# Shortening the end of the last block: split final normalisation and store, earlier activation-table load, extra TensorE work before the last groups

A Trainium2 kernel in raw Bass, reviewed for correctness before it was run.

## The reference

~~~python
import jax, jax.numpy as jnp
from jax import lax
import numpy as np
D_MODEL = 1024
BATCH = 1
SEQ = 1024
DEPTH = 1
CHUNK = 64
N_META = 16
HEAD_DIM = 64
SB_HEADS = 8
SWA_HEADS = 8
SWA_KV_HEADS = 2
SWA_GROUP = SWA_HEADS // SWA_KV_HEADS
SB_WIDTH = SB_HEADS * HEAD_DIM
SWA_WIDTH = SWA_HEADS * HEAD_DIM
SWA_KV_WIDTH = SWA_KV_HEADS * HEAD_DIM
MIX_WIDTH = SB_WIDTH + SWA_WIDTH
IN_WIDTH = 3 * SB_WIDTH + SWA_WIDTH + 2 * SWA_KV_WIDTH
IN_SPLITS = (SB_WIDTH, 2 * SB_WIDTH, 3 * SB_WIDTH, 3 * SB_WIDTH + SWA_WIDTH,
             3 * SB_WIDTH + SWA_WIDTH + SWA_KV_WIDTH)
SB_BLOCK = 128
WINDOW = 128
WINDOW_CHUNKS = WINDOW // CHUNK
ROPE_THETA = 10000.0
PEER_HEADS = 8
PEER_N_KEYS = 128
PEER_N_EXPERTS = PEER_N_KEYS * PEER_N_KEYS
PEER_KEY_DIM = 128
PEER_HALF = PEER_KEY_DIM // 2
PEER_TOPK = 16
PEER_TOKEN_BLOCK = 128
RMS_EPS = 1e-6
kernel_name = 'hybrid_stickbreak_swa_sink_peer_block'
def rmsnorm(x, gain):
    xf = x.astype(jnp.float32)
    y = xf * lax.rsqrt(jnp.mean(xf * xf, axis=-1, keepdims=True) + RMS_EPS)
    return (y * gain.astype(jnp.float32)).astype(x.dtype)
def rope(x, pos):
    half = HEAD_DIM // 2
    inv_freq = ROPE_THETA ** (-jnp.arange(half, dtype=jnp.float32) / half)
    ang = pos.astype(jnp.float32)[:, None] * inv_freq[None, :]
    cos = jnp.cos(ang)[None, :, None, :]
    sin = jnp.sin(ang)[None, :, None, :]
    xf = x.astype(jnp.float32)
    x1, x2 = xf[..., :half], xf[..., half:]
    return jnp.concatenate([x1 * cos - x2 * sin, x2 * cos + x1 * sin], axis=-1).astype(x.dtype)
def stick_breaking_attention(q, k, v):
    L = q.shape[2]
    n_blk = -(-L // SB_BLOCK)
    pad = n_blk * SB_BLOCK - L
    padw = ((0, 0), (0, 0), (0, pad), (0, 0))
    q, k, v = jnp.pad(q, padw), jnp.pad(k, padw), jnp.pad(v, padw)
    scale = HEAD_DIM ** -0.5
    outs = []
    for i in range(n_blk):
        kv_len = (i + 1) * SB_BLOCK
        q_i = q[:, :, i * SB_BLOCK:kv_len]
        k_i, v_i = k[:, :, :kv_len], v[:, :, :kv_len]
        z = jnp.einsum('bhqd,bhkd->bhqk', q_i, k_i).astype(jnp.float32) * scale
        t_idx = i * SB_BLOCK + jnp.arange(SB_BLOCK)
        s_idx = jnp.arange(kv_len)
        mask = s_idx[None, :] < t_idx[:, None]
        log_fail = jnp.where(mask, -jax.nn.softplus(z), 0.0)
        later_fail = lax.cumsum(log_fail, axis=3, reverse=True) - log_fail
        w = jnp.where(mask, jnp.exp(jax.nn.log_sigmoid(z) + later_fail), 0.0)
        outs.append(jnp.einsum('bhqk,bhkd->bhqd', w.astype(v.dtype), v_i))
    return jnp.concatenate(outs, axis=2)[:, :, :L]
def _sink_attend(qx, kx, vx, mask, sink):
    s = jnp.einsum('bcqkgd,bcskd->bckgqs', qx, kx).astype(jnp.float32) * (HEAD_DIM ** -0.5)
    s = jnp.where(mask[None, :, None, None, None, :], s, -jnp.inf)
    sk = jnp.broadcast_to(sink[None, None, :, :, None, None], s.shape[:-1] + (1,))
    p = jax.nn.softmax(jnp.concatenate([s, sk], axis=-1), axis=-1)[..., :-1]
    return jnp.einsum('bckgqs,bcskd->bcqkgd', p.astype(vx.dtype), vx)
def sliding_window_sink_attention(q, k, v, sinks):
    B, L = q.shape[0], q.shape[1]
    n_real = L - N_META
    nc = n_real // CHUNK
    n_prev = WINDOW_CHUNKS - 1
    sink = sinks.astype(jnp.float32).reshape(SWA_KV_HEADS, SWA_GROUP)
    qg = q.reshape(B, L, SWA_KV_HEADS, SWA_GROUP, HEAD_DIM)
    o_meta = _sink_attend(qg[:, None, :N_META], k[:, None, :N_META], v[:, None, :N_META],
                          jnp.ones((1, N_META), dtype=bool), sink)
    o_meta = o_meta.reshape(B, N_META, SWA_WIDTH)
    qr = qg[:, N_META:].reshape(B, nc, CHUNK, SWA_KV_HEADS, SWA_GROUP, HEAD_DIM)
    def band(t):
        tc = t[:, N_META:].reshape(B, nc, CHUNK, SWA_KV_HEADS, HEAD_DIM)
        tp = jnp.pad(tc, ((0, 0), (n_prev, 0), (0, 0), (0, 0), (0, 0)))
        win = jnp.concatenate([tp[:, j:j + nc] for j in range(WINDOW_CHUNKS)], axis=2)
        meta = jnp.broadcast_to(t[:, None, :N_META], (B, nc, N_META, SWA_KV_HEADS, HEAD_DIM))
        return jnp.concatenate([meta, win], axis=2)
    offset = jnp.repeat(jnp.arange(WINDOW_CHUNKS) - n_prev, CHUNK)
    valid = (jnp.arange(nc)[:, None] + offset[None, :]) >= 0
    mask = jnp.concatenate([jnp.ones((nc, N_META), dtype=bool), valid], axis=1)
    o_real = _sink_attend(qr, band(k), band(v), mask, sink).reshape(B, n_real, SWA_WIDTH)
    return jnp.concatenate([o_meta, o_real], axis=1)
def hybrid_mixer(h, ln, w_in, sb_norm, swa_norm, sinks, w_out):
    B, L = h.shape[0], h.shape[1]
    xn = rmsnorm(h, ln)
    proj = xn @ w_in
    qa, ka, va, qb, kb, vb = jnp.split(proj, IN_SPLITS, axis=-1)
    heads_a = lambda t: t.reshape(B, L, SB_HEADS, HEAD_DIM).transpose(0, 2, 1, 3)
    o_a = stick_breaking_attention(heads_a(qa), heads_a(ka), heads_a(va))
    o_a = o_a.transpose(0, 2, 1, 3).reshape(B, L, SB_WIDTH)
    pos = jnp.arange(L)
    qb = rope(qb.reshape(B, L, SWA_HEADS, HEAD_DIM), pos)
    kb = rope(kb.reshape(B, L, SWA_KV_HEADS, HEAD_DIM), pos)
    vb = vb.reshape(B, L, SWA_KV_HEADS, HEAD_DIM)
    o_b = sliding_window_sink_attention(qb, kb, vb, sinks)
    o = jnp.concatenate([rmsnorm(o_a, sb_norm), rmsnorm(o_b, swa_norm)], axis=-1)
    return o @ w_out
def peer_ffn(x, w_query, sub_keys, expert_u, expert_v):
    B, S, D = x.shape
    T = B * S
    n_blk = -(-T // PEER_TOKEN_BLOCK)
    t = jnp.pad(x.reshape(T, D), ((0, n_blk * PEER_TOKEN_BLOCK - T), (0, 0)))
    t = t.reshape(n_blk, PEER_TOKEN_BLOCK, D)
    def block(tb):
        q = (tb @ w_query).reshape(PEER_TOKEN_BLOCK, PEER_HEADS, 2, PEER_HALF)
        s = jnp.einsum('thpd,hpnd->thpn', q, sub_keys)
        s1, i1 = lax.top_k(s[:, :, 0], PEER_TOPK)
        s2, i2 = lax.top_k(s[:, :, 1], PEER_TOPK)
        cand_s = (s1[..., :, None] + s2[..., None, :]).reshape(PEER_TOKEN_BLOCK, PEER_HEADS, PEER_TOPK * PEER_TOPK)
        cand_i = (i1[..., :, None] * PEER_N_KEYS + i2[..., None, :]).reshape(PEER_TOKEN_BLOCK, PEER_HEADS, PEER_TOPK * PEER_TOPK)
        top_s, pos = lax.top_k(cand_s, PEER_TOPK)
        idx = jnp.take_along_axis(cand_i, pos, axis=-1)
        g = jax.nn.softmax(top_s.astype(jnp.float32), axis=-1)
        u = expert_u[idx]
        act = jax.nn.gelu(jnp.einsum('thkd,td->thk', u, tb).astype(jnp.float32), approximate=False)
        coef = (g * act).astype(tb.dtype)
        return jnp.einsum('thk,thkd->td', coef, expert_v[idx])
    out = lax.map(block, t).reshape(n_blk * PEER_TOKEN_BLOCK, D)[:T]
    return out.reshape(B, S, D)
def setup_inputs(seed: int = 0) -> dict:
    key = jax.random.key(seed)
    ks = jax.random.split(key, 16)
    f32 = jnp.float32
    nrm = lambda k, shape, s: jax.random.normal(k, shape, f32) * s
    return {
        'x': nrm(ks[0], (BATCH, SEQ, D_MODEL), 1.0),
        'meta_tokens': nrm(ks[1], (N_META, D_MODEL), 1.0),
        'ln_mix': 1.0 + nrm(ks[2], (DEPTH, D_MODEL), 0.02),
        'w_in': nrm(ks[3], (DEPTH, D_MODEL, IN_WIDTH), D_MODEL ** -0.5),
        'sb_out_norm': 1.0 + nrm(ks[4], (DEPTH, SB_WIDTH), 0.02),
        'swa_out_norm': 1.0 + nrm(ks[5], (DEPTH, SWA_WIDTH), 0.02),
        'sinks': nrm(ks[6], (DEPTH, SWA_HEADS), 0.5),
        'w_out': nrm(ks[7], (DEPTH, MIX_WIDTH, D_MODEL), MIX_WIDTH ** -0.5),
        'ln_ffn': 1.0 + nrm(ks[8], (DEPTH, D_MODEL), 0.02),
        'peer_query': nrm(ks[9], (DEPTH, D_MODEL, PEER_HEADS * PEER_KEY_DIM), D_MODEL ** -0.5),
        'peer_sub_keys': nrm(ks[10], (DEPTH, PEER_HEADS, 2, PEER_N_KEYS, PEER_HALF), PEER_HALF ** -0.5),
        'expert_u': nrm(ks[11], (DEPTH, PEER_N_EXPERTS, D_MODEL), D_MODEL ** -0.5),
        'expert_v': nrm(ks[12], (DEPTH, PEER_N_EXPERTS, D_MODEL), 0.1),
        'final_norm': 1.0 + nrm(ks[13], (D_MODEL,), 0.02),
    }
def reference(x, meta_tokens, ln_mix, w_in, sb_out_norm, swa_out_norm, sinks, w_out,
              ln_ffn, peer_query, peer_sub_keys, expert_u, expert_v, final_norm):
    b = x.shape[0]
    meta = jnp.broadcast_to(meta_tokens.astype(x.dtype)[None], (b, N_META, D_MODEL))
    h = jnp.concatenate([meta, x], axis=1)
    for layer in range(DEPTH):
        h = h + hybrid_mixer(h, ln_mix[layer], w_in[layer], sb_out_norm[layer],
                             swa_out_norm[layer], sinks[layer], w_out[layer])
        if layer == DEPTH - 1:
            h = h[:, N_META:]
        h = h + peer_ffn(rmsnorm(h, ln_ffn[layer]), peer_query[layer], peer_sub_keys[layer],
                         expert_u[layer], expert_v[layer])
    return rmsnorm(h, final_norm)
_drawn_inputs = setup_inputs
def setup_inputs(seed=0):
    import zlib
    import numpy as np
    out = dict(_drawn_inputs(seed))
    spreads = {}
    factors = {'sb_out_norm': 17.387,
     'swa_out_norm': 16.875,
     'sinks': 8.0,
     'ln_ffn': 30.244,
     'final_norm': 7.559}
    for name, (base, spread) in spreads.items():
        noise = np.random.default_rng([zlib.crc32(name.encode()), seed]).standard_normal(out[name].shape)
        drawn = base * np.exp(spread * noise) if base else spread * noise
        out[name] = __import__('jax').numpy.asarray(drawn.astype(out[name].dtype))
    for name, factor in factors.items():
        out[name] = (out[name] * factor).astype(out[name].dtype)
    return out
~~~

## The kernel before

This version passed the check below.

Parts that the change does not touch are left out, as marked.

~~~python
from contextlib import ExitStack
import numpy as np
import concourse.bass as bass
from concourse import mybir
F32 = mybir.dt.float32
U32 = mybir.dt.uint32
ALU = mybir.AluOpType
ACT = mybir.ActivationFunctionType
AX = mybir.AxisListType
P = 128
D = 1024
SEQ = 1024
META = 16
HD = 64
HEADS = 8
PAIRS = HEADS // 2
DC = D // P
NT = SEQ // P
L = SEQ + META
QKW = 3 * P
VW = HEADS * HD + P
CHUNK = 64
WIN = META + 3 * CHUNK
PREV = META + CHUNK
KCOLS = META + CHUNK + SEQ
EPS = 1e-6
QSCALE = HD ** -0.5
NKEYS = 128
NEXP = NKEYS * NKEYS
TOPK = 16
PH = 8
K = PH * TOPK
NEG = -1e30
NB = 9
GRP = 2
NG = K // GRP
HALF = P // GRP
SEGS = []
# ... lines 39 to 43 left out
NC = _at
GW = 2 * P
# ... lines 46 to 49 left out
FIRST_UNITS = [(p, j) for c in (0, 2) for j in (1, 0, NT) for p in (c, c + 1)]
FIRST_AT = 12
LATE = {0: (1, group_units(1, 4)), 1: (2, group_units(2, 2)), 3: (3, group_units(3, 2))}
LATE_OF = (0, 1, 1, 3, 3)
LATE_STEP = {0: (3, 2), 1: (2, 1), 3: (3, 2)}
LATE_AT = {f: [28 + LATE_STEP[f][0] * u // LATE_STEP[f][1] for u in range(len(units))]
           for f, (g, units) in LATE.items()}
LOGS, SOFT, LATER = 2, 4, 4
WEIGHTS = {f: LOGS + (step if each > 1 else 2 * step) for f, (step, each) in LATE_STEP.items()}
Z_BANKS = (2, 4, 5, 3)
ZB = len(Z_BANKS)
LKB = 6
# ... lines 62 to 76 left out
SPANS = ((0, 512), (512, 512), (SEQ, META))
KEY_PARTS = (((0, 2), (2, 6)), ((1, 3), (3, 7)))
AHEAD = 2
QA, KA, QB = range(3)
CHUNKS = ([(QB, p, 0, 1) for p in range(PAIRS)] + [(m, p, 0, 1) for p in range(PAIRS) for m in (QA, KA)]
          + [(QA, 0, 1, 4), (KA, 0, 1, 4), (QA, 1, 1, 4), (KA, 1, 1, 4), (QA, 2, 1, 4)]
          + [(QB, p, 1, 4) for p in range(PAIRS)] + [(KA, 2, 1, 4), (QA, 3, 1, 4), (KA, 3, 1, 4)])
TAIL = len(CHUNKS) - 3
PIECES = ([(m, p, tb, c) for c, (m, p, t0, t1) in enumerate(CHUNKS[:TAIL]) for tb in range(t0, t1)]
          + [CHUNKS[c][:2] + (1, c) for c in range(TAIL, TAIL + 3)]
          + [CHUNKS[c][:2] + (tb, c) for c in range(TAIL, TAIL + 3) for tb in (2, 3)])
NP = len(PIECES)
NH = NP - 6
WB = 3
STB = 4
STAGED = [i for i, (m, p, tb, c) in enumerate(PIECES) if m == QB or tb]
TURNED = [i for i, (m, p, tb, c) in enumerate(PIECES) if m == QB]
K_PIECE = {p: i for i, (m, p, tb, c) in enumerate(PIECES) if m == KA and tb == 0}
CHUNK_END = {c: i for i, (m, p, tb, c) in enumerate(PIECES)}
CHUNK_START = {c: i for i, (m, p, tb, c) in reversed(list(enumerate(PIECES)))}
GAP = (26, 32)
PIECE_AT = {i + (GAP[1] - GAP[0] if i >= GAP[0] else 0): i for i in range(NH)}
NS = max(PIECE_AT) + 1
NARROW = 9
# ... lines 101 to 107 left out
VISIT = [SLOT[:G + 1].count(slot) for G, slot in enumerate(SLOT)]
C_ID, C_TRI, C_ONES, C_M01, C_MNEG, C_PERM = (P * i for i in range(6))
C_IOTA = 6 * P
C_WM = C_IOTA + NC
C_GAIN = C_WM + 2 * WIN
C_LNM = C_GAIN + 8
C_ID64 = C_LNM + DC
C_ALL = C_ID64 + HALF
# ... lines 116 to 127 left out
def block_program(nc, x, meta, w_chunks, w_v, w_kb, consts, rope_cs, w_out, sinks, ln_ffn, fnorm,
                  w_query, keys_t, experts, out):
    with ExitStack() as ctx:
        def sb(name, words):
            return ctx.enter_context(nc.sbuf_tensor(name, [P, words], F32))
        def sem(name):
            return ctx.enter_context(nc.semaphore(name))
        def scratch(name, shape):
            return nc.dram_tensor(name, shape, F32, kind="Internal").ap()
# ... lines 137 to 144 left out
        ps = ctx.enter_context(nc.psum_tensor("ps", [P, 8, 512], F32))
# ... lines 146 to 193 left out
        TOP_AT = 2 * 2048 + 4 * D + 512 + P + 512
# ... lines 195 to 303 left out
        N_SIDE = 3
        block = ctx.enter_context(nc.Block())
        @block.sync
        def _(sp_eng):
# ... lines 308 to 372 left out
            for s in range(NS + 2):
# ... lines 374 to 398 left out
                if 2 <= s < 2 + DC:
                    e.dma_start(wout[:, s - 2, :], w_out[:, s - 2, :]).then_inc(wout_in, 16)
                if 2 + DC <= s < 2 + 2 * DC:
                    e.dma_start(wq[:, s - 2 - DC, :], w_query[:, s - 2 - DC, :]).then_inc(wq_in, 16)
# ... lines 403 to 415 left out
            for i in range(NH, NP):
                store_piece(i)
            e.dma_start(fnb[:, :], fnorm.partition_broadcast(P)).then_inc(fnb_in, 16)
            for m in range(STB):
                e.wait_ge(stage_out[m], 16 * len(STAGED[m::STB]))
            def late_moves(b, first):
# ... lines 422 to 424 left out
                def pair_of(i):
                    return bass.ds(2 * (b - first) + i, 1) if first else slice(i, i + 1)
                def load_queries(i):
                    e.dma_start(lq[:, i % 2:i % 2 + 1, :], lq_dram[:, pair_of(i), GW * g:GW * g + GW]
                                ).then_inc(lq_in[i % 2], 16)
                def store_out(i):
                    gate(e, "sp", lo_ready, ob_ + i + 1)
                    p = 2 * (b - first) + i if first else i
                    e.dma_start(oa_dram[:, 2 * g:2 * g + 2, p, :], grid(lo[:, i % 2, :], 2)).then_inc(lo_out[i % 2], 16)
                gate(e, "sp", mix_done, 4 * b + 8)
                load_queries(0)
                load_queries(1)
                for u, (i, j) in enumerate(units):
# ... lines 438 to 442 left out
                    if j < NT:
                        e.dma_start(grid(lkv[m], 1), lkv_dram[:, pair_of(i), j:j + 1, :].rearrange("p o j c -> p (o j) c")
                                    ).then_inc(lkv_in[m], 16)
                    else:
                        e.dma_start(grid(lkv[m][:, 0:META], 1), lkm_dram[:, pair_of(i), :]).then_inc(lkv_in[m], 16)
                        e.dma_start(grid(lkv[m][0:META, P:2 * P], 1), lvm_dram[:, pair_of(i), :]
                                    ).then_inc(lkv_in[m], 16)
                    for p in range(pairs):
                        if u == last_of(first, p) + LKB:
                            if p + 2 < pairs:
                                load_queries(p + 2)
                            store_out(p)
                gate(e, "sp", lw_used, ub + len(units))
                load_window(b + 2)
                for p in range(pairs):
                    if last_of(first, p) + LKB >= len(units):
                        store_out(p)
                gate(e, "sp", lo_out[0], 8 * (ob_ + pairs))
                gate(e, "sp", lo_out[1], 8 * (ob_ + pairs))
                load_first_half(b + 2)
            def store_block(b):
                e.wait_ge(out_ready, b + 1)
                e.dma_start(out[P * b:P * b + P, :], h2cur[:, :]).then_inc(out_done, 16)
            for b in range(NT):
                if b:
                    store_block(b - 1)
                    e.wait_ge(out_done, 16 * b)
                    e.sem_inc(h2_free, 1)
                if b < NT - 1:
                    e.wait_ge(h2_copied, b + 1)
                    load_rows(b + 1)
                if b < len(LATE_OF):
                    late_moves(b, LATE_OF[b])
                elif b + 2 < NT:
                    gate(e, "sp", mix_done, 4 * b + 8)
                    load_window(b + 2)
                    load_first_half(b + 2)
            store_block(NT - 1)
            e.wait_ge(out_done, 16 * NT)
        @block.gpsimd
        def _(pool):
            g = nc.gpsimd
            pool.sem_inc(xT_kept, AHEAD)
            g.memset(g1, 0.0).then_inc(zeroed, 1)
            def keep_xT(n, u, rows, into):
                gate(pool, "pool", xT_ready, n + 1 + AHEAD)
                g.tensor_copy(into, xTc[:, u, :, 0:rows]).then_inc(xT_kept, 1)
            with g.Fori(0, NT // 2) as m:
                for u in range(2):
                    keep_xT(2 * m + u, u, P,
                            xnT[:, bass.ds(m, 1), :, P * u:P * u + P].rearrange("p o c n -> p (o c) n"))
            keep_xT(NT, 0, META, xnM[:, :, :])
            def add_to(acc, sp, c0, own):
                if own:
                    i = g.tensor_copy(acc[:, :, c0:c0 + P], sp[:, :, c0:c0 + P])
                if c0 + own < GW:
                    i = g.tensor_tensor(acc[:, :, c0 + own:GW], acc[:, :, c0 + own:GW], sp[:, :, c0 + own:GW], ALU.add)
                return i
            for u, (p, j) in enumerate(FIRST_UNITS):
                if j < NT:
                    r, c0, own = extent(0, j)
                    gate(pool, "pool", ltri_done, u + 1)
                    add_to(facc[:, p % 2, :, :], lsp[:, u % 2, :, :], c0, own).then_inc(lacc_ready, 1)
            def late_add(b, first, u):
                g_, units = LATE[first]
                i, j = units[u]
                if j < NT:
                    r, c0, own = extent(g_, j)
                    gate(pool, "pool", ltri_done, unit_base(b, first) + u + 1)
# ... lines 512 to 516 left out
            def gathers_of(b, late=None):
                for k in range(K):
# ... lines 519 to 522 left out
                    G = K * b + k
                    if G % GRP == 0 and G // GRP in opens:
                        semaphore, value = opens[G // GRP]
                        gate(pool, "pool", semaphore, value)
                    if BEFORE[G] is not None:
                        gate(pool, "pool", rows_used, NB + BEFORE[G] + 1)
                    g.indirect_dma_start(uv[:, SLOT[G], :], None, experts,
                                         bass.IndirectOffsetOnAxis(idx[b % 2][:, k:k + 1], 0)
                                         ).then_inc(rows_in[SLOT[G]], 16)
                    if late is not None and k % GRP == GRP - 1:
                        for u in late_units(late, k // GRP - NB // GRP - LATER):
                            late_add(b, late, u)
            for b in range(NT):
                gathers_of(b, LATE_OF[b] if b < len(LATE_OF) else None)
        @block.scalar
        def _(act):
# ... lines 539 to 542 left out
            act.wait_ge(consts_in, 16)
            def log_exp_table():
                act.sem_inc(passed["act"], 1)
                a.preload_act_table_set("natural_log_exp_and_others")
            def rsqrt_mean(r, sums, n):
                log_exp_table()
                link(a.activation(r, sums, ACT.Ln, scale=1.0 / n, bias=epscol[0:r.shape[0], :]))
                return a.activation(r, r, ACT.Exp, scale=-0.5)
            act.wait_ge(eps_set, 1)
            def front(n, u, rows, m):
                act.wait_ge(x_in[u], 16 * m + 16)
                link(a.activation((hnrep[:, 0, :], h2cur)[u][0:rows, :], xt[0:rows, u, :], ACT.Square,
                                  accum_out=nssq[0:rows, u:u + 1]))
                rsqrt_mean(nr[0:rows, u:u + 1], nssq[0:rows, u:u + 1], D).then_inc(squared, 1)
            def back(n, u, rows):
                act.wait_ge(v_summed, n + 1 + AHEAD)
# ... lines 559 to 578 left out
            def keep_piece(i):
# ... lines 580 to 588 left out
                act.wait_ge(proj_summed, i + 1)
                a.activation(into, ps[:, piece_bank(i), 0:w], ACT.Copy, scale=1.0 if m == KA else QSCALE).then_inc(proj_kept, 1)
            def unit_logs(u, az, z):
                link(a.activation(az, z, ACT.Abs))
                link(a.activation(az, az, ACT.Exp, scale=-1.0))
                a.activation(az, az, ACT.Ln, bias=1.0).then_inc(llog_ready, 1)
            def bank(u, r, c0):
                return grid(ps[0:r, Z_BANKS[u % ZB], :], 2)[:, :, c0:GW]
# ... lines 597 to 605 left out
            def first_weights(u):
# ... lines 607 to 610 left out
                act.wait_ge(ltri_done, u + 1)
                a.activation(grid(fw[0:r, u % 2, :], 2)[:, :, c0:GW], bank(u, r, c0), ACT.Exp).then_inc(lw_ready, 1)
            def late_logs(b, first, u):
                ub = unit_base(b, first)
# ... lines 615 to 620 left out
            def late_weights(b, first, u):
# ... lines 622 to 625 left out
                act.wait_ge(ltri_done, ub + u + 1)
                a.activation(lw[u % 2][0:r, :, c0:GW], bank(u, r, c0), ACT.Exp).then_inc(lw_ready, 1)
            def tile_step(step, t):
                if step == "exp":
                    act.wait_ge(max_ready, t + 1)
                    for h in range(HEADS):
                        a.activation(ssb[:, h, :], ssb[:, h, :], ACT.Exp, bias=nmx[:, h:h + 1],
                                     accum_out=rs[:, h:h + 1])
                    a.activation(se, se, ACT.Exp).then_inc(exp_ready, 1)
                elif step == "pT":
                    for i in range(2):
# ... lines 637 to 644 left out
                elif step == "oa":
                    if t == 0:
                        act.wait_ge(oa_first, PAIRS)
                    else:
                        act.wait_ge(oa_in, 16 * t)
                    a.activation(sq[:, 0:4, :], oa[:, :, :], ACT.Square).then_inc(ob_ready, 1)
                elif step == "h2sq":
                    act.wait_ge(h2_ready, t + 1)
                    link(a.activation(hnn, hs[:, :], ACT.Square, accum_out=r3[:, 0:1]))
                    rsqrt_mean(r3[:, 1:2], r3[:, 0:1], D).then_inc(h2_squared, 1)
                elif step == "r2":
                    act.wait_ge(ssq_done, t + 1)
                    rsqrt_mean(r2, ps[:, 7, 0:2], HEADS * HD).then_inc(r2_ready, 1)
                elif step == "hnT":
                    for i in range(2):
# ... lines 660 to 671 left out
                elif step == "gexp":
                    act.wait_ge(gate_in, t + 1)
                    a.activation(gn[:, 0:K // 2], gn[:, 0:K // 2], ACT.Exp).then_inc(gate_exp, 1)
                elif step == "gexp2":
                    act.wait_ge(gate_in2, t + 1)
                    a.activation(gn[:, K // 2:K], gn[:, K // 2:K], ACT.Exp).then_inc(gate_exp2, 1)
            at0 = {8: "exp", 10: "pT", 11: "ob", 21: "oa", 22: "r2", 24: "h2sq", 26: "hnT", 43: "gexp"}
            for s in range(NS + 1):
                if s - 1 in PIECE_AT:
                    keep_piece(PIECE_AT[s - 1])
                c = s - FIRST_AT
                if 1 <= c <= len(FIRST_UNITS) // 2:
                    first_weights(2 * c - 2)
                    first_weights(2 * c - 1)
                if 0 <= c < len(FIRST_UNITS) // 2:
                    first_logs(2 * c)
                    first_logs(2 * c + 1)
                if s in at0:
                    tile_step(at0[s], 0)
                if s in (30, 31):
                    if s == 30:
                        gate(act, "act", fo_out, 16 * PAIRS)
                    for part in range(2):
                        tile_step(({30: "qT", 31: "keys"}[s], part), 0)
                if s == FIRST_AT:
                    act.wait_ge(wout_in, 16 * DC)
                if FIRST_AT <= s < FIRST_AT + DC:
                    last = a.activation(wout[:, s - FIRST_AT, :], wout[:, s - FIRST_AT, :], ACT.Copy,
                                        scale=mixgain[:, s - FIRST_AT:s - FIRST_AT + 1])
                    if s == FIRST_AT + DC - 1:
                        last.then_inc(wout_scaled, 1)
            at = {5: "exp", 8: "pT", 10: "ob", 11: "oa", 13: "r2", 16: "h2sq", 19: "hnT", 24: ("qT", 0),
                  26: ("keys", 0), 28: ("qT", 1), 30: ("keys", 1), 50: "gexp"}
            def finish(b):
                act.wait_ge(h3_ready, b + 2)
                link(a.activation(ssb_v[:, 0:D], h2cur[:, :], ACT.Square, accum_out=r4[:, 0:1]))
                rsqrt_mean(r4[:, 1:2], r4[:, 0:1], D).then_inc(h3_squared, 1)
            def experts_of(b, more, late=None):
                for n in range(NG):
                    act.wait_ge(dotted, K * b + GRP * (n + 1))
                    link(a.activation(actv[:, GRP * n:GRP * n + GRP], actv[:, GRP * n:GRP * n + GRP], ACT.Gelu))
                    act.wait_ge(gid_ready, NG * b + n + 1)
                    for k in range(GRP * n, GRP * n + GRP):
                        a.activation(uv[:, SLOT[K * b + k], 0:HALF], gid[(NG * b + n) % 3][:, k % GRP, :], ACT.Copy,
                                     scale=actv[:, k:k + 1]).then_inc(diag_ready, 1)
                    if b == 0 and 1 <= n <= NP - NH:
                        keep_piece(NH + n - 1)
                    if n == 1 and b:
                        finish(b - 1)
                    if more and n in at:
                        tile_step(at[n], b + 1)
                    if n == 24:
                        tile_step("gexp2", b)
                    if late is not None and (late_units(late, n - WEIGHTS[late]) or late_units(late, n - LOGS)):
                        log_exp_table()
                        for u in late_units(late, n - WEIGHTS[late]):
                            late_weights(b, late, u)
                        for u in late_units(late, n - LOGS):
                            late_logs(b, late, u)
            own.settle()
            for b in range(NT):
                experts_of(b, b < NT - 1, LATE_OF[b] if b < len(LATE_OF) else None)
            finish(NT - 1)
        @block.vector
        def _(dve):
            v = nc.vector
            own = Own(dve, dve_own)
# ... lines 739 to 741 left out
            v.memset(onecol, 1.0)
            v.memset(epscol, EPS).then_inc(eps_set, 1)
            dve.wait_ge(consts_in, 16)
            def polish(r, sums, n):
                rows, w = r.shape
                m, q = (newton[0:rows, w * i:w * i + w] for i in range(2))
                v.tensor_scalar(m, sums, 1.0 / n, EPS, ALU.mult, ALU.add)
                link(v.tensor_tensor(q, r, r, ALU.mult))
                link(v.tensor_tensor(q, q, m, ALU.mult))
                link(v.tensor_scalar(q, q, -0.5, 1.5, ALU.mult, ALU.add))
                link(v.tensor_tensor(r, r, q, ALU.mult))
            def front(n, u, rows):
                dve.wait_ge(squared, n + 1)
                polish(nr[0:rows, u:u + 1], nssq[0:rows, u:u + 1], D)
                v.tensor_scalar(xt[0:rows, u, :], xt[0:rows, u, :], nr[0:rows, u:u + 1], None, ALU.mult
                                ).then_inc(scaled, 1)
            def back(n, u, rows):
# ... lines 759 to 761 left out
                for c in range(0, DC, 4):
                    last = v.tensor_tensor(
                        xTc[:, u, c:c + 4, 0:rows], grid(ps[:, 2 * u + c // 4, :], 4)[:, :, 0:rows],
                        lnmix[:, c:c + 4].unsqueeze(2).to_broadcast([P, 4, rows]), ALU.mult)
                last.then_inc(xT_ready, 1)
            front(0, 0, P)
# ... lines 768 to 778 left out
            back(NT, 0, META)
            def rotate(into, t, turned_, cols):
                v.tensor_tensor(t, turned_, sin[:, cols], ALU.mult)
                link(v.tensor_tensor(into, into, cos[:, cols], ALU.mult))
                return v.tensor_tensor(into, into, t, ALU.add)
            dve.wait_ge(cs_in, 16)
            for i, (c0, w) in enumerate(SPANS):
                cols = slice(c0, c0 + w)
                dve.wait_ge(k_turned, i + 1)
                rotate(kbx[:, cols], kbt[:, cols], ps[:, 3 + i, 0:w], cols).then_inc(k_roped, 1)
            own.settle()
            def rope_piece(i):
# ... lines 791 to 858 left out
            def tile_step(step, t):
                if step == "mask":
# ... lines 861 to 873 left out
                    v.tensor_tensor(se, sinkb[:, :], mx, ALU.subtract)
                    v.tensor_scalar(nmx, mx, -1.0, None, ALU.mult).then_inc(max_ready, 1)
                elif step == "norm":
                    dve.wait_ge(exp_ready, t + 1)
                    link(v.tensor_tensor(rden, rs, se, ALU.add))
                    link(v.reciprocal(rden, rden))
                    v.tensor_tensor(ssb[:, :, :], ssb[:, :, :], rden.unsqueeze(2).to_broadcast([P, HEADS, WIN]),
                                    ALU.mult).then_inc(p_ready, 1)
                elif step == "pT":
                    for i in range(2):
# ... lines 884 to 889 left out
                elif step == "h2":
# ... lines 891 to 895 left out
                    v.scalar_tensor_tensor(out=hg, in0=ps[:, 4:6, :], scalar=r2[:, 1:2], in1=hg,
                                           op0=ALU.mult, op1=ALU.add).then_inc(h2_ready, 1)
                elif step == "hn":
                    dve.wait_ge(h2_squared, t + 1)
                    polish(r3[:, 1:2], r3[:, 0:1], D)
                    v.scalar_tensor_tensor(out=hnn, in0=hs, scalar=r3[:, 1:2], in1=lnb[:, :],
                                           op0=ALU.mult, op1=ALU.mult).then_inc(hn_ready, 1)
                elif step[0] == "cands":
                    tile_step(("scores", step[1]), t)
# ... lines 905 to 919 left out
                elif step[0] == "gate":
                    heads, cols = slice(4 * step[1], 4 * step[1] + 4), slice(K // 2 * step[1], K // 2 * step[1] + K // 2)
                    v.tensor_tensor(gn3[:, heads, :], tops[:, heads, :],
                                    tops[:, heads, 0:1].to_broadcast([P, 4, TOPK]), ALU.subtract
                                    ).then_inc((gate_in, gate_in2)[step[1]], 1)
                    spread(idx[t % 2], idxf, cols.start, cols.stop).then_inc((idx_ready, idx_ready2)[step[1]], 1)
                elif step[0] == "routed":
                    if step[1] == 0:
                        dve.wait_ge(gate_exp, t + 1)
                    else:
                        dve.wait_ge(gate_exp2, t + 1)
                    heads = slice(4 * step[1], 4 * step[1] + 4)
                    link(v.tensor_reduce(gsum[:, heads], gn3[:, heads, :], AX.X, ALU.add))
                    link(v.reciprocal(gsum[:, heads], gsum[:, heads]))
                    link(v.tensor_tensor(gn3[:, heads, :], gn3[:, heads, :],
                                         gsum[:, heads].unsqueeze(2).to_broadcast([P, 4, TOPK]), ALU.mult))
                    spread(gates[t % 2], gn, K // 2 * step[1], K // 2 * step[1] + K // 2
                           ).then_inc((routed, routed2)[step[1]], 1)
# ... lines 938 to 941 left out
                elif step[0] == "pick":
                    h = step[1]
                    eq = eq_pT if h < PH // 2 else eq_ssb
                    top16(tops, pos, cs, (h,))
                    link(v.tensor_copy(posf[:, h, :], pos[:, h, :]))
                    every = [P, 2, TOPK // 2, NC]
                    link(v.tensor_tensor(eq, iota.unsqueeze(1).unsqueeze(1).to_broadcast(every),
                                         grid(posf[:, h, :], 2).unsqueeze(3).to_broadcast(every), ALU.is_equal))
                    link(v.tensor_tensor(eq, eq, ci[:, h, :].unsqueeze(1).unsqueeze(1).to_broadcast(every), ALU.mult))
                    link(v.tensor_reduce(grid(idxf3[:, h, :], 2), eq, AX.X, ALU.add))
            at = {4: "mask", 6: "norm", 8: "pT", 14: "r2", 15: "h2", 17: "hn", 33: ("scores", 0), 34: ("numbers", 0),
# ... lines 953 to 957 left out
            at0 = {7: "mask", 9: "norm", 10: "pT", 23: "r2", 24: "h2", 25: "hn", 36: ("scores", 0), 37: ("numbers", 0),
                   42: ("gate", 0), 44: ("routed", 0)}
            for h in range(4):
                at0.update({32 + h: ("top", h), 38 + h: ("pick", h)})
            at0.update({45: ("top", 4), 46: ("top", 5)})
            dve.wait_ge(side_out, 16 * 6)
            for s in range(NS + 2):
                if s - 2 in PIECE_AT and PIECES[PIECE_AT[s - 2]][0] == QB:
                    rope_piece(PIECE_AT[s - 2])
                c = s - FIRST_AT
                if 0 <= c < len(FIRST_UNITS) // 2:
                    first_softplus(2 * c)
                    first_softplus(2 * c + 1)
                if c in (5, 8):
                    dve.wait_ge(lw_used, len(FIRST_UNITS) * (c - 2) // 6)
                    first_out(2 * (c // 3) - 2)
                    first_out(2 * (c // 3) - 1)
                if s in at0:
                    if at0[s] == ("top", 0):
                        dve.wait_ge(kf_out, 16 * 2 * PAIRS)
                    tile_step(at0[s], 0)
            dve.wait_ge(proj_summed, CHUNK_END[TAIL - 1] + 1)
            def add_rows(b):
                dve.wait_ge(rows_used, K * b + K + NB)
                hg = h2cur[:, :].rearrange("p (a n) -> p a n", a=2)
                v.tensor_tensor(hg, ps[:, 0:2, :], hg, ALU.add).then_inc(h3_ready, 1)
            def finish(b):
                dve.wait_ge(h3_squared, b + 1)
                polish(r4[:, 1:2], r4[:, 0:1], D)
                dve.wait_ge(fnb_in, 16)
                v.scalar_tensor_tensor(out=h2cur[:, :], in0=h2cur[:, :], scalar=r4[:, 1:2], in1=fnb[:, :],
                                       op0=ALU.mult, op1=ALU.mult).then_inc(out_ready, 1)
            def gated_ident(m):
                b, n = m // NG, m % NG
                if n == 0:
                    dve.wait_ge(routed, b + 1)
                if n == NG // 2:
                    dve.wait_ge(routed2, b + 1)
                if m >= 3:
                    dve.wait_ge(diag_ready, GRP * (m - 2))
                v.tensor_tensor(gid[m % 3][:, :, :], ident64.unsqueeze(1).to_broadcast([P, GRP, HALF]),
                                gates[b % 2][:, GRP * n:GRP * n + GRP].unsqueeze(2).to_broadcast([P, GRP, HALF]),
                                ALU.mult).then_inc(gid_ready, 1)
            def experts_of(b, more, late=None):
                if b:
                    dve.wait_ge(dotted, K * b)
                else:
                    gated_ident(0)
                repeat_rows()
                for n in range(NG + 1):
                    if n < NG:
                        for k in range(GRP * n, GRP * n + GRP):
                            slot = SLOT[K * b + k]
                            dve.wait_ge(rows_in[slot], 16 * VISIT[K * b + k])
                            v.tensor_tensor_reduce(uv[:, slot, 0:D], uv[:, slot, 0:D], hnrep[:, k % GRP, :], 1.0, 0.0,
                                                   ALU.mult, ALU.add, actv[:, k:k + 1]).then_inc(dotted, 1)
                        if NG * b + n + 1 < NG * NT:
                            gated_ident(NG * b + n + 1)
                    if n == 0 and b:
                        add_rows(b - 1)
                    if n == 3 and b:
                        finish(b - 1)
                    if n == 7:
                        dve.wait_ge(h2_free, b + 1)
                        v.tensor_copy(h2cur[:, :], hs).then_inc(h2_copied, 1)
                    if late is not None:
                        for u in late_units(late, n - SOFT):
                            late_softplus(b, late, u)
                        for i in range(LATE[late][1][-1][0] + 1):
                            if n == LATE_AT[late][last_of(late, i)] + WEIGHTS[late] + 3:
                                late_out(b, late, i)
                    if more and n in at:
                        tile_step(at[n], b + 1)
                    if b == 0 and n < 2:
                        tile_step(("top", 6 + n), 0)
                    if n in at_own:
                        tile_step(at_own[n], b)
            own.settle()
            for b in range(NT):
                experts_of(b, b < NT - 1, LATE_OF[b] if b < len(LATE_OF) else None)
            add_rows(NT - 1)
            finish(NT - 1)
        @block.tensor
        def _(pe):
            t_ = nc.tensor
            pe.sem_inc(v_summed, AHEAD)
            pe.sem_inc(rows_used, NB)
# ... lines 1045 to 1081 left out
            for i, (c0, w) in enumerate(SPANS):
                pe.wait_ge(k_kept, i + 1)
                t_.matmul(ps[:, 3 + i, 0:w], perm, kbx[:, c0:c0 + w], start=True, stop=True).then_inc(k_turned, 1)
            def sum_piece(i):
                m, p, tb, c = PIECES[i]
# ... lines 1087 to 1112 left out
            def unit_scores(u, h, r, c0, k, q):
                rows = slice(HD * h, HD * h + HD)
                t_.matmul(bank(u, r, c0)[:, h, :], k[rows, 0:r], q[rows, c0:GW], start=h == 0, stop=False,
                          skip_group_check=True).then_inc((lz_half, lz_ready)[h], 1)
            def unit_later(u, r, c0, own, sp, acc):
                rest = c0 + own
# ... lines 1119 to 1195 left out
            def tile_step(step, t):
# ... lines 1197 to 1240 left out
                elif step == "hnT":
                    pe.wait_ge(hn_ready, t + 1)
                    for c in range(DC):
                        last = t_.transpose(ps[:, 2 + c // 4, P * (c % 4):P * (c % 4) + P],
                                            hnn[:, P * c:P * c + P], ident)
                        if c % 4 == 3:
                            last.then_inc(hnT_done, 1)
                elif step[0] == "query":
# ... lines 1249 to 1252 left out
                    for c in range(DC):
                        last = t_.matmul(ps[:, 4 + h // 4, P * (h % 4):P * (h % 4) + P], wq[:, c, P * h:P * h + P],
                                         hnT[:, c, :], start=c == 0, stop=c == DC - 1)
                    last.then_inc(qT_done, 1)
                elif step[0] == "keys":
                    pe.wait_ge(qT_kept, 2 * t + 1 + step[1])
                    for i, bank in KEY_PARTS[step[1]]:
                        rows = slice(HD * (i // 2), HD * (i // 2) + HD)
                        for h in range(4):
                            last = t_.matmul(ps[:, bank, P * h:P * h + P], qT[rows, 4 * (i % 2) + h, :],
                                             keysT[rows, 4 * (i % 2) + h, :], start=True, stop=True)
                        last.then_inc(key_done, 1)
            at0 = {7: ["scores"], 10: ["pT"], 11: ["pv"], 21: [("mix", 2), ("mix", 3)],
                   22: ["ssq", ("mix", 0), ("mix", 1)], 26: ["hnT"], 31: [("keys", 0), ("keys", 1)]}
            at0.update({27 + i: [("query", 2 * i), ("query", 2 * i + 1)] for i in range(4)})
            for s in range(NS + 1):
# ... lines 1269 to 1274 left out
                        first_later(u)
                for h in range(2):
                    for u in (2 * c, 2 * c + 1):
                        if 0 <= u < len(FIRST_UNITS):
                            first_scores(u, h)
                for step in at0.get(s, ()):
                    tile_step(step, 0)
                if s in PIECE_AT:
                    sum_piece(PIECE_AT[s])
                if s - 1 in PIECE_AT and PIECES[PIECE_AT[s - 1]][0] == QB:
                    turn_piece(PIECE_AT[s - 1])
            at = {3: ["scores"], 7: ["pT"], 9: ["pv"], 10: [("mix", 0)], 11: [("mix", 1)], 12: ["ssq", ("mix", 2)],
                  13: [("mix", 3)], 18: ["hnT"], 29: [("keys", 1)]}
            at.update({20 + h: [("query", h)] for h in range(PH)})
            at[25].append(("keys", 0))
            def experts_of(b, more, late=None):
                for n in range(NG):
                    if late is not None:
                        for u in late_units(late, n):
                            late_scores(b, late, u, 0)
                    if n == 0:
                        pe.wait_ge(h3_ready, b + 1)
                    pe.wait_ge(diag_ready, K * b + GRP * n + GRP)
                    for i in range(2):
                        for j in range(GRP):
                            slot = SLOT[K * b + GRP * n + j]
                            last = t_.matmul(ps[HALF * j:HALF * j + HALF, i, :], uv[:, slot, 0:HALF],
                                             uv[:, slot, D + 512 * i:D + 512 * i + 512], start=n == 0, stop=n == NG - 1)
                            if i == 1:
                                last.then_inc(rows_used, 1)
                    if b == 0 and n < NP - NH:
                        sum_piece(NH + n)
                    if more:
                        for step in at.get(n, ()):
                            tile_step(step, b + 1)
                    if late is not None:
                        for u in late_units(late, n - LATER):
                            late_later(b, late, u)
                        for u in late_units(late, n - WEIGHTS[late] - 1):
                            late_weigh(b, late, u)
                        for u in late_units(late, n):
                            late_scores(b, late, u, 1)
            for b in range(NT):
                experts_of(b, b < NT - 1, LATE_OF[b] if b < len(LATE_OF) else None)
def constants():
    f = np.float32
    s, t = np.arange(P)[:, None], np.arange(P)[None, :]
    c = np.zeros((P, C_ALL), f)
    c[:, C_ID:C_ID + P] = s == t
    c[:, C_TRI:C_TRI + P] = -(s >= t).astype(f)
    c[:, C_ONES:C_ONES + P] = -1
    c[:, C_M01:C_M01 + P] = s < t
    c[:, C_MNEG:C_MNEG + P] = np.where(s < t, 0, NEG)
    c[:, C_PERM:C_PERM + P] = s == (t // HD) * HD + (t + HD // 2) % HD
    c[:, C_IOTA:C_IOTA + NC] = np.arange(NC)
    c[:, C_ID64:C_ID64 + HALF] = s % HALF == np.arange(HALF)[None, :]
    part = np.concatenate([[0] * META, [1] * CHUNK, [2] * CHUNK, [3] * CHUNK])[None, :]
    chunk = s // CHUNK
    seen = (part == 0) | (part == 1 + chunk) | (part == 2 + chunk)
    c[:, C_WM:C_WM + WIN] = np.where(seen & (part != 1), 0, NEG)
    c[:, C_WM + WIN:C_WM + 2 * WIN] = np.where(seen, 0, NEG)
    return c
def rope_table():
# ... lines 1338 to 1341 left out
    angle = (position[None, :] * np.tile(freq, P // half)[:, None]).astype(f)
    sign = np.where(np.arange(P) % HD < half, f(-1), f(1))[:, None]
    return np.concatenate([np.cos(angle), sign * np.sin(angle)], axis=1).astype(f)
def kernel(x, meta_tokens, ln_mix, w_in, sb_out_norm, swa_out_norm, sinks, w_out, ln_ffn, peer_query,
# ... lines 1346 to 1372 left out
    for name, array in given:
        arrays["in_" + name] = np.ascontiguousarray(array)
        args.append(nc.dram_tensor("in_" + name, array.shape, F32, kind="ExternalInput").ap())
    out = nc.dram_tensor("result", (SEQ, D), F32, kind="ExternalOutput").ap()
# ... lines 1377 to 1380 left out
~~~

## The change

The change cuts the serial tail after the last expert group of block 7. VectorE does the final scaling in two column halves so that the store of the first half overlaps the computing of the second. ScalarE loads the log/exp table before it waits for the last residual sum, which takes the load off the critical path. TensorE gets ten throwaway matmuls in groups 58 to 62 to keep its array busy and its clock up for the last real matmuls.

~~~diff
--- before.py
+++ after.py
@@ -476,10 +476,13 @@
                 elif b + 2 < NT:
                     gate(e, "sp", mix_done, 4 * b + 8)
                     load_window(b + 2)
                     load_first_half(b + 2)
-            store_block(NT - 1)
-            e.wait_ge(out_done, 16 * NT)
+            for h in range(2):
+                e.wait_ge(out_ready, NT + h)
+                cols = slice(D // 2 * h, D // 2 * h + D // 2)
+                e.dma_start(out[P * (NT - 1):P * NT, cols], h2cur[:, cols]).then_inc(out_done, 16)
+            e.wait_ge(out_done, 16 * NT + 16)
         @block.gpsimd
         def _(pool):
             g = nc.gpsimd
             pool.sem_inc(xT_kept, AHEAD)
@@ -702,11 +705,16 @@
                         last.then_inc(wout_scaled, 1)
             at = {5: "exp", 8: "pT", 10: "ob", 11: "oa", 13: "r2", 16: "h2sq", 19: "hnT", 24: ("qT", 0),
                   26: ("keys", 0), 28: ("qT", 1), 30: ("keys", 1), 50: "gexp"}
             def finish(b):
+                if b == NT - 1:
+                    log_exp_table()
                 act.wait_ge(h3_ready, b + 2)
                 link(a.activation(ssb_v[:, 0:D], h2cur[:, :], ACT.Square, accum_out=r4[:, 0:1]))
-                rsqrt_mean(r4[:, 1:2], r4[:, 0:1], D).then_inc(h3_squared, 1)
+                if b < NT - 1:
+                    log_exp_table()
+                link(a.activation(r4[:, 1:2], r4[:, 0:1], ACT.Ln, scale=1.0 / D, bias=epscol))
+                a.activation(r4[:, 1:2], r4[:, 1:2], ACT.Exp, scale=-0.5).then_inc(h3_squared, 1)
             def experts_of(b, more, late=None):
                 for n in range(NG):
                     act.wait_ge(dotted, K * b + GRP * (n + 1))
                     link(a.activation(actv[:, GRP * n:GRP * n + GRP], actv[:, GRP * n:GRP * n + GRP], ACT.Gelu))
@@ -984,10 +992,12 @@
             def finish(b):
                 dve.wait_ge(h3_squared, b + 1)
                 polish(r4[:, 1:2], r4[:, 0:1], D)
                 dve.wait_ge(fnb_in, 16)
-                v.scalar_tensor_tensor(out=h2cur[:, :], in0=h2cur[:, :], scalar=r4[:, 1:2], in1=fnb[:, :],
-                                       op0=ALU.mult, op1=ALU.mult).then_inc(out_ready, 1)
+                for h in range(2 if b == NT - 1 else 1):
+                    cols = slice(D // 2 * h, D // 2 * h + D // 2) if b == NT - 1 else slice(0, D)
+                    v.scalar_tensor_tensor(out=h2cur[:, cols], in0=h2cur[:, cols], scalar=r4[:, 1:2], in1=fnb[:, cols],
+                                           op0=ALU.mult, op1=ALU.mult).then_inc(out_ready, 1)
             def gated_ident(m):
                 b, n = m // NG, m % NG
                 if n == 0:
                     dve.wait_ge(routed, b + 1)
@@ -1301,8 +1311,11 @@
                             last = t_.matmul(ps[HALF * j:HALF * j + HALF, i, :], uv[:, slot, 0:HALF],
                                              uv[:, slot, D + 512 * i:D + 512 * i + 512], start=n == 0, stop=n == NG - 1)
                             if i == 1:
                                 last.then_inc(rows_used, 1)
+                    if b == NT - 1 and NG - 6 <= n < NG - 1:
+                        for i in range(2):
+                            t_.matmul(ps[:, 2 + i, :], ident, wout[:, i, 0:512], start=True, stop=True)
                     if b == 0 and n < NP - NH:
                         sum_piece(NH + n)
                     if more:
                         for step in at.get(n, ()):
~~~

## The check

The check is the build for the chip, then a run in the instruction-level simulator with its race detector on. The run must end, and the outputs must be finite and agree with the reference within bounds. The ways it can end:

A. it passes
B. a data race: two accesses to the same memory (SBUF, PSUM or DRAM) that nothing orders, a PSUM bank conflict among them
C. a semaphore race: a wait that different increments can meet, or an increment or clear that is not ordered with a wait and can change what the wait sees
D. deadlock or hang: instructions wait on each other for ever, whether the build finds the cycle, the simulator stops, or the run times out
E. NaN or inf turns up in an output or on the way
F. wrong values: finite, but they differ from the reference by more than the check allows
G. a read of memory that was never written or still holds another tile's data, or an access out of bounds
H. the build refuses the kernel: no space, an operand or instruction that the hardware rules do not allow, or a check of the builder such as low-precision accumulation
I. the chip stops the program with an error

## The review, before the run

**Throwaway matmuls, PSUM side.** They write `ps[:, 2 + i, :]`, banks 2 and 3, for `NG - 6 <= n < NG - 1`. With NG = 64 that is n = 58..62 of b = 7.

The open expert groups sit in banks 0 and 1. The Trainium skill (PSUM — Partial Sum Buffer) says a starting matmul clears written-bits only in its own 2 KiB bank, so the running sums survive. Starting matmuls in other banks already run inside these groups, for example `("query", h)` and `("keys", 1)`.

Banks 2 and 3 are also used by the transposes `ps[:, 2 + c // 4, ...]`, by `KEY_PARTS` and by `Z_BANKS`.
- In block 7 `more` is false and `late` is None, since `LATE_OF` has five entries. PE therefore issues no tile or late step there.
- Remaining tile steps are `at_own` on VectorE and `gexp2` at n = 24 on ScalarE; the latter touches only `gn`.
- `gated_ident` waits on `routed2` at `n == NG // 2`, and VectorE itself raises `routed2`. The second-half scores, tops, picks and gates must therefore be issued before that, at about n = 31.

Ordering is also explicit. At n = 58 PE waits `diag_ready >= 896 + 116 + 2 = 1014`. ScalarE raises that after `gid_ready`, which VectorE raises after all its earlier reads. Both readers are therefore ordered before the first throwaway write. Afterwards VectorE reads only `ps[:, 0:2, :]`, and ScalarE reads no PSUM in `finish`.

**Throwaway matmuls, SBUF side.** `ident` and `wout[:, i, 0:512]` are fp32. The output is 128 by 512 fp32, exactly one bank. `wout` was loaded and scaled during the front, and its values are finite. Its last earlier use is the mix of tile 7 in block 6, n = 10..13. The only open suspicion is whether left-out allocation lines give `wout`'s bytes to something after that, such as a gather slot released through `opens`. Nothing shown does so: `uv` and `wout` are addressed as separate buffers, and the visible writes to `wout` are the front DMA and the in-place scaling. This place deserves the least trust.

**PE counts.** The new matmuls carry no increment. `rows_used` still ends at 9 + 1024 = 1033, which is what `add_rows(7)` waits for.

**`out_ready`.** Blocks 0..6 give 7; the last `finish` gives 2, total 9. SP waits `NT + h`, which is 8 and then 9. One in-order engine raises it, so 8 means that the first half is done.

**`out_done`.** Seven earlier stores give 112, and SP has waited for 112 before the tail. Two half stores add 32, making 144, equal to `16 * NT + 16`. The two DMAs share the semaphore, but the only wait needs the full sum, so partial completions cannot satisfy it.

**`h2cur` in the tail.** The first DMA reads columns 0..511 while VectorE writes 512..1023 in place, so the bytes are disjoint. Both VectorE halves read `r4[:, 1:2]` after `polish` ends in a `link`. No later block reuses `h2cur`. Destinations `out[P * (NT - 1):P * NT, cols]` are disjoint and cover the rows. For b < 7, `cols = slice(0, D)` reproduces the old instruction.

**ScalarE.** `finish` calls `log_exp_table()` once on either path, so `passed["act"]` keeps its count. For b < 7 the order Square, table, Ln, Exp is unchanged. `epscol` is already used as a 128-row AP, so `bias=epscol` equals the old slice. For b = 7 Square runs under the log/exp set. The Trainium skill (ScalarE: Activation LUTs) says cheap functions fill every set. Gelu is also used without an explicit preload, so the build places needed loads itself. The Square to Ln and Ln to Exp dependencies keep their `link`.

**Deadlock.** ScalarE's earlier preload waits on nothing. SP's waits match the increments, and PE gains no wait.

**Numerics.** The final scaling is the same per-element expression, and the throwaway results are never read.

Chances: A 94, B 2, C 0.5, D 0.5, E 0.5, F 0.5, G 0.5, H 1, I 0.5.

Forecast: A.

## The result

The version passed the check. It also gave the right result on a Trainium2 chip.

## Which parts matter

Each of these was run through the same check:

- the change without its part at lines 480 to 481 (from `store_block(NT - 1)`) of the kernel before: failed with a data race ("RaceCondition: Single-core race (core 0) / READ(h2cur) without proper synchronization with prior op WRITE(h2cur) which is DVE instruction #4824, but this READ is only synchronized with DVE instructions through #4823. The current op is SDMA packets on HWDGE queue of SP (qSPDynamicHW) engines 0,1,2,3,4,5,6,7,8,9,10,11,12,13,14,15 (#297 on engine 0). / Prior Instruction I-18374 : DVE TensorScalarPtr out=[dt.float32@h2cur_set+512:[[1024, 128], [1, 512]]] in=[dt.float32@h2cur_set+512:[[1024, 128], [1, 512]], dt.float32@small_set+49:[[64, 128], [1, 1]], dt.flo")
- the change without its part at lines 706 to 708 (from `act.wait_ge(h3_ready, b + 2)`) of the kernel before: passed the check
- the change without its part at lines 988 to 989 (from `v.scalar_tensor_tensor(out=h2cur[:, :], in0=h2cur[:, :], scalar=r4[:, `) of the kernel before: deadlocked ("DeadlockException: Deadlock detected! / simulate(): machine quiescent with 5 timeline(s) still parked — deadlock: /   core 0 I-24753: parked on SemWait { wait: SyncWait { sync_type: semaphore, id: 97, ant_name: Some("barrier_Pool_Activation_PE_DVE_SP_release"), wait_mode: sem_ge_imm, wait_value: Some(1), wait_reg: None }, receive_overhead_ns: 4 }")

## Why

The version holds because the two sides of the split tail count the same events. The runs with a part left out show that neither side stands alone.

**`out_ready` and `h2cur`.** Blocks 0 to 6 raise `out_ready` once each, which gives 7. `finish(7)` now raises it twice, to 8 and 9. SP waits `e.wait_ge(out_ready, NT + h)`, that is 8 and then 9, and each DMA reads only the `cols` whose increment it has seen. While the first DMA reads columns 0 to 511, VectorE may be writing columns 512 to 1023.

With SP's old tail kept, `store_block(NT - 1)` waits for 8 and reads the whole tile. The detector reports a read of `h2cur` against DVE instruction #4824, whose output starts at `h2cur_set+512` with 512 columns. The read was synchronised "through #4823". So the value 8 stands for the first half only.

With VectorE's old single instruction kept, `out_ready` ends at 8. In code order, `finish(NT - 1)` is VectorE's last call, and it raises the eighth and last increment. SP passes its wait for 8, stores half 0, then waits for 9, which no remaining instruction raises. The run ended in a deadlock. The printed line shows a timeline parked on a barrier named after all five engines, which fits engines that have finished and wait for SP. SP's own line is not printed.

**`out_done`.** Seven earlier stores give 112, and SP waited for 112 at the top of trip b = 7. Two half stores add 32, which gives 144, and the last wait is `16 * NT + 16` = 144. Both halves may complete in any mixture, since only the full sum is waited for. A last wait left at 128 could be met by a mixture of both stores (not run).

**The TensorE filler.** At n = 58 to 62 of b = 7 it writes banks 2 and 3, ten matmuls in all, while the accumulating groups sit in banks 0 and 1. `start=True` in banks 2 and 3 therefore leaves those sums alone. A filler aimed at bank 0 or 1 with `start=True` would have discarded running sums (not run).

Before the first filler, PE waits for `diag_ready` at 896 + 116 + 2 = 1014. That value rests on a `gid_ready` that VectorE raises after its second-half gating, and so after its earlier reads of those banks (the reads and `at_own` stand in lines left out above). The filler carries no increment, so `rows_used` still ends at 9 + 1024 = 1033, the value `add_rows(7)` waits for. No run left out the filler alone. Its safety rests on this argument and on the pass of the whole version.

**ScalarE.** `log_exp_table()` is called once on either path of `finish`. For b = 7 it follows every Gelu of block 7 in program order. Square and Ln keep their `link` calls. Reverting this part also passed, so the other parts do not need it for correctness.

The evidence does not settle whether any part saves time. The bodies of `link`, `gate` and `Own` and the buffer layout are left out above, so their share rests on the passing runs.

## On a chip

The version also gave the right result on a Trainium2 chip, so correctness there rests on a run. Whether the ten filler matmuls keep the PE clock up is open: the Trainium skill (TensorE: Matmul & The Clock Gate) describes a free-running activity window of about 3.4 µs, and no timing is shown.

## The review in hindsight

The forecast of A was right. The deciding step was the count under `out_ready`: "Blocks 0..6 give 7; the last `finish` gives 2, total 9. SP waits `NT + h`, which is 8 and then 9."

The runs with a part left out confirm both ends of that count. The old store raced with the second half, and the old single scaling left SP short of 9.

The review named the filler's read of `wout` as the place of least trust, because the buffer layout is left out. The pass and the chip run show no harm there. The review gave the filler's ordering with numbers (`diag_ready` at 1014, banks 2 and 3 against 0 and 1), which is the right kind of argument.

No step of the review is contradicted by the runs. The two slips nearest to hand, changing only SP or only VectorE, could have been named with their letters, D and B respectively.

## What to carry to other kernels

When one counted event is split into two, recount the producer and the consumer together. In these runs, splitting only the producer let the old wait pass after half the data and raced, and splitting only the consumer left a wait that nothing could meet. When several DMAs in flight together raise one semaphore, wait only for their full sum, because partial completions of different DMAs can add up to a smaller value. When a matmul with `start=True` is added beside an open accumulation, check that it lies in another PSUM bank, or in other 32-partition quadrants of the same bank, and that other engines' accesses to the bank and quadrants it writes are ordered with it.
